# A change to a kernel

A Trainium2 kernel in raw Bass. Each change is traced through the code before it is run; then its result is given, and at the end why.

## The inputs

From the reference program:

~~~python
D_MODEL = 1024
BATCH = 1
SEQ = 512
DEPTH = 4
N_MIXERS = 4
EPS = 1e-6
CONV_WIDTH = 1024
CONV_K = 3
FOX_HEADS = 8
FOX_HEAD_DIM = 128
FOX_WIDTH = FOX_HEADS * FOX_HEAD_DIM
Q_BLOCK = 128
GDN_HEADS = 8
GDN_HEAD_DIM = 128
GDN_WIDTH = GDN_HEADS * GDN_HEAD_DIM
GDN_CONV_K = 4
GDN_CHUNK = 64
SWA_HEADS = 16
SWA_KV_HEADS = 4
SWA_GROUP = SWA_HEADS // SWA_KV_HEADS
SWA_HEAD_DIM = 64
SWA_WIDTH = SWA_HEADS * SWA_HEAD_DIM
SWA_KV_WIDTH = SWA_KV_HEADS * SWA_HEAD_DIM
WINDOW = 128
ROPE_THETA = 10000.0
N_CONV_LAYERS = (DEPTH + 3) // 4
N_FOX_LAYERS = (DEPTH + 2) // 4
N_GDN_LAYERS = (DEPTH + 1) // 4
N_SWA_LAYERS = DEPTH // 4
DEPTH_2 = 1
N_MEM = 256
SB_HEADS = 8
SB_HEAD_DIM = 64
SB_WIDTH = SB_HEADS * SB_HEAD_DIM
ML_HEADS = 4
ML_HEAD_DIM = 128
ML_WIDTH = ML_HEADS * ML_HEAD_DIM
ML_CONV = 4
ML_CHUNK = 128
XA_HEADS = 4
XA_HEAD_DIM = 128
XA_WIDTH = XA_HEADS * XA_HEAD_DIM
N_BRANCH = 3
D_FF = 2816
FF_CONV = 3
IN_TOTAL = sum(IN_SIZES)
_drawn_inputs = setup_inputs
def setup_inputs(seed=0):
    out = dict(first_inputs(seed))
    for name, value in second_inputs(seed + 1).items():
        if name != "x":
            out[name + "_2"] = value
    return out
def setup_inputs(seed=0):
    import zlib
    import numpy as np
    out = dict(_drawn_inputs(seed))
    spreads = {}
    factors = {'swa_sinks': 8.0,
     'g_mix_2': 4.313,
     'ml_conv_b_2': 64.0,
     'ml_b_i_2': 200.0,
     'ml_g_out_2': 34.358,
     'g_mem_2': 8.0,
     'xa_g_q_2': 8.0,
     'xa_g_k_2': 8.0,
     'g_ffn_2': 13.55,
     'ff_conv_b_2': 27.482}
    for name, (base, spread) in spreads.items():
        noise = np.random.default_rng([zlib.crc32(name.encode()), seed]).standard_normal(out[name].shape)
        drawn = base * np.exp(spread * noise) if base else spread * noise
        out[name] = __import__('jax').numpy.asarray(drawn.astype(out[name].dtype))
    for name, factor in factors.items():
        out[name] = (out[name] * factor).astype(out[name].dtype)
    return out
~~~

## The kernel

This version passes the check below. Parts that the changes do not touch are left out, as marked.

~~~python
from contextlib import ExitStack
import numpy as np
import concourse.bass as bass
from concourse import mybir
P = 128
T = 512
D = 1024
NT = T // P
ND = D // P
MEM = 256
FOX_H = GDN_H = 8
ML_H = XA_H = 4
SWA_H, SWA_KV = 16, 4
SB_H = 8
HD = 64
FF = 2816
NF = FF // P
# ... lines 18 to 24 stand in the diff
        tiles[tag or (weight, i)] = len(tiles)
        for k in range(0, kc, KU):
            n = min(KU, kc - k)
            units.append((weight, i, k0 + k, n, cols, operand, tokens, k == 0, k + n == kc, len(tiles) - 1))
    def residual(weight):
        for i in range(ND):
            tile(weight, i, ND, P, "y")
# ... lines 32 to 89 left out
for _n, _k in COL_NAMES:
    COL[_n] = sum(k for _, k in COL_NAMES[:len(COL)])
NCOL = sum(k for _, k in COL_NAMES)
# ... lines 93 to 99 stand in the diff
    m = {"ident": p == f, "ones": p >= 0 * f, "mean_d": (p >= 0 * f) / D, "mean_h": (p >= 0 * f) / P,
         "upper_incl": f >= p, "upper": f > p, "neg_lower_incl": -1.0 * (f <= p), "neg_ones": -1.0 * (p >= 0 * f),
         "causal_add": np.where(f <= p, 0, NEG), "window_add": np.where(f > p, 0, NEG)}
    half = HD // 2
    rot = np.zeros((P, P))
    for o in range(P):
        lo = o % HD < half
        rot[o + half if lo else o - half, o] = -1.0 if lo else 1.0
    m["rot"] = rot
    for g in range(2):
        dup = 1.0 * (p == g * HD + f % HD)
# ... lines 111 to 117 stand in the diff
    freq = (np.float32(10000.0) ** (-np.arange(half, dtype=np.float32) / np.float32(half))).astype(np.float32)
    return np.ascontiguousarray(freq[np.arange(P) % half][:, None])
def block_program(nc, a, out):
    f32, f32r, i32 = mybir.dt.float32, mybir.dt.float32r, mybir.dt.int32
    ALU, ACT, AX = mybir.AluOpType, mybir.ActivationFunctionType, mybir.AxisListType
    mult, add, sub, mx, mn = ALU.mult, ALU.add, ALU.subtract, ALU.max, ALU.min
    with ExitStack() as ctx:
        def sb(name, shape, dt=f32):
            return ctx.enter_context(nc.sbuf_tensor(name, shape, dt))
        sems = {}
        def s(name):
            if name not in sems:
                sems[name] = ctx.enter_context(nc.semaphore(name))
            return sems[name]
        x = sb("x", [P, ND, T])
        xw_hi, xw_lo = sb("xw_hi", [P, ND, T], f32r), sb("xw_lo", [P, ND, T], f32r)
        y_hi, y_lo = sb("y_hi", [P, 12, T], f32r), sb("y_lo", [P, 12, T], f32r)
        raw = sb("raw", [P, RAW, KU * P])
        w_hi, w_lo = sb("w_hi", [P, SPLIT, KU * P], f32r), sb("w_lo", [P, SPLIT, KU * P], f32r)
        rstd = sb("rstd", [P, T])
# ... lines 138 to 144 stand in the diff
        ps_att = ctx.enter_context(nc.psum_tensor("ps_att", [P, 4, T], f32))
        ps_aux = ctx.enter_context(nc.psum_tensor("ps_aux", [P, T], f32))
# ... lines 147 to 160 left out
        def mat(name):
            return mats[:, MAT[name], :]
# ... lines 163 to 167 left out
        def blk(ap, i, n=1):
            return ap[:, i * P:(i + n) * P]
# ... lines 170 to 178 left out
        A = carve()
        conv = dict(c=A(T), u=A(2 + T), t=A(T), b=A(T), z=A(T), s=A(T))
        A = carve()
        fox = dict(q=A(2, T), k=A(2, T), v=A(2, T), z=A(2, T), L=A(NT, T), PT=A(NT, T), cb=A(T), vt=A(NT, P),
                   c=A(T), ab=A(T), r1=A(T), ones=A(T), st=A(3, NT))
        A = carve()
        gdn = dict(q=A(2, T), k=A(2, T), v=A(2, T), z=A(2, T), kb=A(T), qd=A(T), DT=A(T), LT=A(T), LTm=A(T), X=A(T),
                   Tm=A(T), U=A(T), QK=A(T), G=A(T), eG=A(T), beta=A(T), g=A(T), u=A(3 + T), t=A(T), n=A(T),
                   S=A(P), cols=A(4, NT, 8), ea=A(1))
        gdn.update(be=gdn["kb"], el=gdn["qd"], r1=gdn["DT"], r2=gdn["LT"], r3=gdn["LTm"], ones=gdn["X"],
                   kbg=gdn["DT"], kd=gdn["LT"], vb=gdn["LTm"], nwT=gdn["X"], vn=gdn["Tm"])
        A = carve()
        swa = dict(k=A(4, T), vp=A(4, 2, NT * P), cos=A(T), sin=A(T), q=A(T), qr=A(T), z=A(2, T), L=A(NT, 2 * P),
                   PT=A(2, 2 * NT - 1, P), st=A(4, NT), s2=v_tmp[:])
        A = carve()
        mk = A(2 * ND, MEM)
        memx = mk[:, ND:2 * ND, :]
        kv_end = 2 * ND * MEM
        mem_k, mem_v = mk[:, 0:XA_H, :], mk[:, XA_H:2 * XA_H, :]
        A = carve()
# ... lines 199 to 201 left out
        ml.update(g=ml["t2"], ones=ml["rn"], r1=ml["den"])
        A = carve()
# ... lines 204 to 206 left out
        A = carve()
        A(2 * XA_H * MEM)
        xa = dict(q=A(2, T), kn=A(XA_H, MEM), vt=A(XA_H, 2, P), L=A(NT, MEM), PT=A(2, T), t=A(T), n=A(T), st=A(3, NT))
        A = carve()
        mg = dict(m=A(ND, T), sg=A(2, T), t=A(T))
        A = carve()
        ff = dict(v=A(2 + T), g=A(2 + T), tv=A(T), tg=A(2, T), s=A(2, T))
        A = carve()
# ... lines 215 to 224 left out
        def _(sp):
# ... lines 226 to 233 left out
            sp.dma_start(memx.rearrange("p a b -> p (a b)"), a["mem"]).then_inc(s("mem_in"), 16)
            for n, (w, i, k0, kc, c, _, _, _, _, t) in enumerate(UNITS):
                if n >= RAW:
                    sp.wait_ge(s("w_split"), 2 * (n - RAW + 1))
                sp.dma_start(raw[:, n % RAW, 0:kc * c], a[w][i][:, k0 * c:(k0 + kc) * c]).then_inc(s(f"w_raw{n % RAW}"), 16)
# ... lines 239 to 243 left out
        def _(pool):
            for n, (w, i, k0, kc, c, _, _, _, _, t) in enumerate(UNITS):
                pool.wait_ge(s(f"w_raw{n % RAW}"), 16 * (n // RAW + 1))
                if n >= SPLIT:
                    pool.wait_ge(s("unit_done"), n - SPLIT + 1)
                r, h, l = raw[:, n % RAW, 0:kc * c], w_hi[:, n % SPLIT, 0:kc * c], w_lo[:, n % SPLIT, 0:kc * c]
                pool.tensor_scalar(h, r, 1.0, 0.0, mult, add).then_inc(s("w_split"), 1)
                pool.wait_ge(s("w_split"), 2 * n + 1)
                pool.tensor_tensor(l, r, h.bitcast(f32), sub).then_inc(s("w_split"), 1)
        @block.vector
        def _(dve):
            count = {}
            def made(name):
                count[name] = count.get(name, 0) + 1
                return count[name]
            def step(ins):
                ins.then_inc(s("dve_step"), 1)
                dve.wait_ge(s("dve_step"), made("dve_step"))
            def tt(o, p, q, op):
                return dve.tensor_tensor(o, p, q, op)
# ... lines 264 to 270 left out
            def evac(t, dst, n=P, tokens=T, scale=None):
                ps, freed = take(t)
                tt(dst, ps[0:n, 0:tokens], (rstd if scale is None else scale)[0:n, 0:tokens], mult).then_inc(s(freed), 1)
                dve.wait_ge(s(freed), made(freed))
            def split(src, hi, lo, ready):
                step(dve.tensor_copy(hi, src))
                tt(lo, src, hi.bitcast(f32), sub).then_inc(s(ready), 1)
                dve.wait_ge(s(ready), made(ready))
            def normed(m, norm):
                name, base = NORM_COL[norm]
# ... lines 281 to 286 stand in the diff
                    tt(x[:, m, :], x[:, m, :], ps, add).then_inc(s(freed), 1)
# ... lines 288 to 293 stand in the diff
                    step(ts(t, u[:, back:back + T], col(weight, back * stride + j), mult))
                else:
                    step(ts(t, u[:, back:back + T], col(weight, back * stride + j), mult, bias, add))
                for k in range(back):
                    tap = stt(t, u[:, k:k + T], col(weight, k * stride + j), t, mult, add)
                    if k == back - 1 and signal:
                        tap.then_inc(s(signal), 1)
                        dve.wait_ge(s(signal), made(signal))
# ... lines 302 to 311 stand in the diff
                split(v_tmp[:, 0:MEM], memv[0][:, m, :], memv[1][:, m, :], "mem_ready")
            dve.wait_ge(s("mem_sq"), ND)
            step(dve.memset(conv["u"][:, 0:2], 0.0))
            dve.wait_ge(s("rstd_ready"), 1)
# ... lines 316 to 328 left out
            dve.wait_ge(s("rstd_ready"), 2)
# ... lines 330 to 333 left out
            ts(F["r1"][0:8, :], F["r1"][0:8, :], row("fox_b_f", 8), add).then_inc(s("softplus_in"), 1)
# ... lines 335 to 337 left out
            dve.tensor_tensor_scan(F["c"][0:8, :], F["ones"][0:8, :], F["r1"][0:8, :], 0.0, mult, add).then_inc(s("fox_c"), 1)
            dve.wait_ge(s("fox_c"), made("fox_c"))
            for r in range(FOX_H + 1):
# ... lines 341 to 343 left out
                if h >= 0:
                    st = F["st"]
                    dve.wait_ge(s("fox_cb"), h + 1)
                    for i in range(NT):
                        n = (i + 1) * P
                        dve.wait_ge(s("fox_scores"), NT * h + i + 1)
                        stt(F["L"][:, i, 0:n], ps_att[:, i, 0:n], FOX_HD ** -0.5, F["cb"][:, 0:n], mult, sub).then_inc(s("fox_scored"), 1)
# ... lines 351 to 373 left out
                if h >= 0:
                    dve.wait_ge(s("fox_o"), h + 1)
                    dve.wait_ge(s("z_silu"), h + 9)
                    tt(v_tmp[:], ps_aux[:], F["z"][:, h % 2, :], mult).then_inc(s("head_out"), 1)
# ... lines 378 to 380 left out
            dve.wait_ge(s("rstd_ready"), 3)
# ... lines 382 to 389 left out
            ts(F["r2"][R8, :], F["r2"][R8, :], row("gdn_dt_bias", 8), add).then_inc(s("softplus_in"), 1)
# ... lines 391 to 394 left out
            for c in range(NT):
                dve.tensor_tensor_scan(blk(F["g"][R8, :], c), blk(F["ones"][R8, :], c), blk(F["r2"][R8, :], c), 0.0, mult, add).then_inc(s("gdn_cumsum"), 1)
# ... lines 397 to 404 left out
            def gdn_tile(r, part):
# ... lines 406 to 415 left out
                conv_taps(F["t"], F["u"], 4, "gdn_w_conv", 3 * 8, part * 8 + r, signal="gdn_conv")
# ... lines 417 to 421 left out
            def gdn_head(h, fill):
                q_, k_, v_, z_ = (F[n][:, h % 2, :] for n in "qkvz")
# ... lines 424 to 430 stand in the diff
                dve.wait_ge(s("gdn_bcG"), h + 1)
                step(tt(F["qd"], q_, F["eG"], mult))
                step(tt(b4(F["DT"]), b4(F["G"]), colb(3), add))
                ts(F["DT"], F["DT"], 0.0, mn).then_inc(s("gdn_diff"), 1)
                dve.wait_ge(s("gdn_diff"), made("gdn_diff"))
                fill(2)
# ... lines 437 to 464 stand in the diff
                step(tt(b4(F["kd"]), b4(ps_att[:, 0, :]), colb(2), mult))
                tt(b4(F["vb"]), b4(ps_att[:, 3, :]), colb(0), mult).then_inc(s("gdn_vb"), 1)
                dve.wait_ge(s("gdn_vb"), made("gdn_vb"))
                fill(2)
                for c in range(NT):
                    dve.wait_ge(s("gdn_vn"), NT * h + c + 1)
                    dve.tensor_copy(blk(F["vn"], c), blk(ps_att[:, 1, :], c)).then_inc(s("gdn_vn_out"), 1)
                    dve.wait_ge(s("gdn_vn_out"), made("gdn_vn_out"))
                    if c < NT - 1:
                        dve.wait_ge(s("gdn_S"), (NT - 1) * h + c + 1)
                        if c == 0:
                            dve.tensor_copy(F["S"], ps_aux[:, 0:P]).then_inc(s("gdn_state"), 1)
                            dve.wait_ge(s("gdn_state"), made("gdn_state"))
                        else:
                            stt(F["S"], F["S"], F["eG"][:, (c + 1) * P - 1:(c + 1) * P], ps_aux[:, 0:P], mult, add).then_inc(s("gdn_state"), 1)
# ... lines 480 to 483 left out
                stt(v_tmp[:], ps_att[:, 0, :], col("gdn_norm_w"), F["eG"], mult, mult).then_inc(s("gdn_on"), 1)
# ... lines 485 to 487 left out
            for r in range(GDN_H + 1):
                done = [0]
                def fill(n, r=r, done=done):
                    if r < GDN_H:
                        for k in range(done[0], min(done[0] + n, 4 * ND)):
                            if k % ND == ND - 1:
                                gdn_tile(r, k // ND)
                    done[0] += n
# ... lines 496 to 500 left out
            dve.wait_ge(s("rstd_ready"), 4)
# ... lines 502 to 522 left out
            for vt in range(2):
                evac(tile_of("swa_w_in", 10 + vt), F["q"])
                dve.wait_ge(s("swa_vT"), vt + 1)
                for g in range(2):
                    src = ps_aux[:].rearrange("p (b c) -> p b c", b=NT)[:, :, g * HD:(g + 1) * HD]
                    for half in range(2):
                        dst = F["vp"][:, 2 * vt + g, half, :].rearrange("p (b c) -> p b c", b=NT)
                        dve.tensor_copy(dst[:, :, half * HD:(half + 1) * HD], src).then_inc(s("swa_v"), 1)
                        dve.wait_ge(s("swa_v"), made("swa_v"))
            for j in range(ND):
# ... lines 533 to 538 left out
                tt(F["q"], F["q"], F["s2"], add).then_inc(s("swa_q"), 1)
# ... lines 540 to 542 left out
                for half in range(2):
# ... lines 544 to 560 left out
                    tt(F["L"], F["L"], st[:, 3, :].unsqueeze(2).to_broadcast([P, NT, 2 * P]), mult).then_inc(s("swa_p"), 1)
                    dve.wait_ge(s("swa_p"), made("swa_p"))
                    for pairs in range(2):
                        dve.wait_ge(s("swa_ptT"), 2 * n + pairs + 1)
                        b0, nb = (0, 3) if pairs == 0 else (3, 4)
                        dve.tensor_copy(F["PT"][:, half, b0:b0 + nb, :].rearrange("p b c -> p (b c)"),
                                          ps_att[:, 2 * half + pairs, 0:nb * P]).then_inc(s("swa_pt"), 1)
# ... lines 568 to 570 left out
                tt(v_tmp[:], ps_aux[:], F["z"][:, j % 2, :], mult).then_inc(s("head_out"), 1)
                dve.wait_ge(s("head_out"), made("head_out"))
                split(v_tmp[:], y_hi[:, j, :], y_lo[:, j, :], "y_ready")
            for m in range(ND):
                ps, freed = take(tile_of("swa_w_out", m))
                tt(x[:, m, :], x[:, m, :], ps, add).then_inc(s(freed), 1)
# ... lines 577 to 586 stand in the diff
            dve.wait_ge(s("rstd_ready"), 6)
            F = ml
            R4 = slice(0, 4)
# ... lines 590 to 592 left out
            step(ts(F["g"][R4, :], F["g"][R4, :], row("ml_b_i_2", 4), add))
            evac(tile_of("ml_w_f", 0), F["r1"][R4, :], n=ML_H)
            ts(F["r1"][R4, :], F["r1"][R4, :], row("ml_b_f_2", 4), add).then_inc(s("softplus_in"), 1)
# ... lines 596 to 602 left out
            tt(F["m"][R4, :], F["nm"][R4, :], F["m"][R4, :], sub).then_inc(s("rows_ready"), 1)
# ... lines 604 to 607 left out
            for r in range(ML_H + 1):
                h = r - 1
                for part in range(4):
                    if h >= 0:
                        hh, rn, den = F["t2"], F["rn"], F["den"]
                        if part == 0:
                            dve.wait_ge(s("ml_M"), h + 1)
                            for j in range(NT):
                                ts(F["ST"][:, OFF[j]:OFF[j] + T - j * P], F["M"][:, j * P:], F["gc"][:, j, h:h + 1], add, 0.0, mn).then_inc(s("ml_diff"), 1)
                                dve.wait_ge(s("ml_diff"), made("ml_diff"))
                            for j in range(NT):
# ... lines 619 to 621 left out
                                tt(F["ST"][:, OFF[j]:OFF[j] + P], F["ST"][:, OFF[j]:OFF[j] + P], mat("upper_incl"), mult).then_inc(s("ml_st"), 1)
# ... lines 623 to 652 left out
            for r in range(SB_H // 2 + 1):
                j = r - 1
                for part in range(3):
                    if j >= 0:
# ... lines 657 to 663 left out
                        if part < 2:
                            half, n = part, 2 * j + part
# ... lines 666 to 699 left out
            for h in range(XA_H):
# ... lines 701 to 719 left out
                dve.tensor_copy(v_tmp[:], ps_aux[:]).then_inc(s("head_out"), 1)
# ... lines 721 to 723 left out
            for m in range(ND):
                for b, wt in enumerate(("w_sb_out_2", "w_ml_out_2", "w_xa_out_2")):
# ... lines 726 to 730 left out
                    stt(dst, F["sg"][:, n % 2, :], 1.0, ps, add, mult).then_inc(s(freed), 1)
# ... lines 732 to 741 left out
            dve.wait_ge(s("rstd_ready"), 7)
            def down(g):
                for m in range(ND):
                    ps, freed = take(TILES[("down", g, m)])
                    tt(x[:, m, :], x[:, m, :], ps, add).then_inc(s(freed), 1)
# ... lines 747 to 759 left out
        def _(act):
            count = {}
            def made(name):
                count[name] = count.get(name, 0) + 1
                return count[name]
            def step(ins):
                ins.then_inc(s("act_step"), 1)
                act.wait_ge(s("act_step"), made("act_step"))
            def root(o, i, signal):
# ... lines 769 to 791 stand in the diff
                k = norm_no[0]
                for m in range(ND):
                    if tiles:
# ... lines 795 to 804 stand in the diff
                act.wait_ge(bank_read(tile_of("conv_w_in", 3 * ND + j)), reads(tile_of("conv_w_in", 3 * ND + j)))
                if j:
# ... lines 807 to 809 left out
            norm([tile_of("conv_w_out", m) for m in range(ND)])
# ... lines 811 to 816 left out
            for r in range(FOX_H + 1):
                h = r - 1
                st = F["st"]
                if h >= 0:
                    act.wait_ge(s("fox_bc"), h + 1)
                    act.activation(F["cb"], ps_aux[:], ACT.Copy).then_inc(s("fox_cb"), 1)
# ... lines 823 to 829 left out
                    act.activation(F["vt"].rearrange("p a b -> p (a b)"), ps_aux[:], ACT.Copy).then_inc(s("fox_v"), 1)
                    act.wait_ge(s("fox_v"), made("fox_v"))
                    for j in range(1, NT, 2):
                        act.wait_ge(s("fox_pt"), NT * h + j + 1)
                        act.activation(F["PT"][:, j, j * P:], ps_att[:, j, j * P:], ACT.Copy).then_inc(s("fox_pt_act"), 1)
# ... lines 835 to 855 left out
            for c in range(NT):
                act.activation(blk(F["el"][R8, :], c), blk(F["g"][R8, :], c), ACT.Exp, scale=-1.0, bias=F["g"][R8, (c + 1) * P - 1:(c + 1) * P]).then_inc(s("gdn_eg"), 1)
                act.wait_ge(s("gdn_eg"), made("gdn_eg"))
            def gdn_tile(r, part):
# ... lines 860 to 873 left out
                act.wait_ge(s("gdn_silu"), made("gdn_silu"))
                if part < 2:
# ... lines 876 to 882 stand in the diff
                act.wait_ge(s("gdn_bcG"), made("gdn_bcG"))
                act.wait_ge(s("gdn_diff"), h + 1)
# ... lines 885 to 896 stand in the diff
                fill(2)
                for c in range(NT):
                    fill(1)
                act.wait_ge(s("gdn_out"), h + 1)
                act.activation(sq[:, 0, :], ps_att[:, 0, :], ACT.Square).then_inc(s("gdn_osq"), 1)
# ... lines 902 to 904 left out
            for r in range(GDN_H + 1):
                done = [0]
                def fill(n, r=r, done=done):
                    if r < GDN_H:
                        for k in range(done[0], min(done[0] + n, 4 * ND)):
                            if k % ND == ND - 1:
                                gdn_tile(r, k // ND)
                    done[0] += n
# ... lines 913 to 986 left out
            for n in range(SB_H):
                half = n % 2
# ... lines 989 to 1039 left out
        def _(pe):
# ... lines 1041 to 1076 left out
            def tile(n=1):
                for _ in range(n):
                    t = UNITS[at[0]][9]
                    while at[0] < len(UNITS) and UNITS[at[0]][9] == t:
                        project(1)
            aux_reader = [("mats_in", 16)]
            def aux(reader, n):
                last, aux_reader[0] = aux_reader[0], (reader, n)
                return s(last[0]), last[1]
            def mm(o, l, r, start=True, stop=True):
                return pe.matmul(o, l, r, start=start, stop=stop)
            def tr(o, i, n=P):
# ... lines 1089 to 1117 stand in the diff
                b = h % 2
                if r < FOX_H:
                    tile()
                if h >= 0:
                    pe.wait_ge(s("fox_c"), 1)
                    pe.wait_ge(*aux("fox_cb", h + 1))
# ... lines 1124 to 1128 left out
                    for i in range(NT):
                        mm(ps_att[:, i, 0:(i + 1) * P], blk(F["q"][:, b, :], i), F["k"][:, b, 0:(i + 1) * P]).then_inc(s("fox_scores"), 1)
                if r < FOX_H:
                    tile()
                if h >= 0:
                    pe.wait_ge(bank_read(tile_of("fox_w_in", 16 + h)), reads(tile_of("fox_w_in", 16 + h)))
                    pe.wait_ge(*aux("fox_v", h + 1))
# ... lines 1136 to 1141 left out
                if h >= 0:
                    pe.wait_ge(s("fox_scored"), NT * (h + 1))
                    for j in range(NT):
                        for i in range(j, NT):
                            pe.wait_ge(s("fox_p"), NT * h + i + 1)
                            last = tr(blk(ps_att[:, j, :], i), blk(F["L"][:, i, :], j))
# ... lines 1148 to 1151 left out
                if h >= 0:
                    pe.wait_ge(*aux("head_out", h + 1))
                    for j in range(NT):
                        pe.wait_ge(s("fox_pt_act" if j % 2 else "fox_pt_dve"), 2 * h + j // 2 + 1)
# ... lines 1156 to 1164 stand in the diff
            for i, name in enumerate(("beta", "be", "el", "r2")):
                for c in range(NT):
                    last = tr(ps_aux[:, (i * NT + c) * 8:(i * NT + c + 1) * 8], blk(F[name][0:8, :], c), n=8)
                    if i == 3 and c == NT - 1:
                        last.then_inc(s("rows_turned"), 1)
            def gdn_tile(r, part):
                if part in (1, 2):
                    pe.wait_ge(s("gdn_sq"), 2 * r + part)
                    pe.wait_ge(*aux("gdn_rn", 2 * r + part))
                    mm(ps_aux[:], mat("ones"), sq[:, 1, :]).then_inc(s("gdn_ss"), 1)
            def four(o, l, r, start=True, stop=True):
                for c in range(NT):
                    last = mm(blk(o, c), l(c), r(c), start, stop)
                return last
            def gdn_head(h, fill):
                q_, k_, v_, z_ = (F[n][:, h % 2, :] for n in "qkvz")
                X, Y, Z, V = (ps_att[:, i, :] for i in range(4))
                B = lambda name: (lambda c: blk(F[name], c))
                pe.wait_ge(s("gdn_on"), h)
# ... lines 1184 to 1220 stand in the diff
                for c in range(NT):
                    last = mm(blk(Y, c), blk(F["U"], c), blk(F["vb"], c), True, not c)
                    if not (c):
                        last.then_inc(s("gdn_vn"), 1)
                    if c:
                        pe.wait_ge(s("gdn_nw"), h + 1)
                        pe.wait_ge(s("gdn_state"), (NT - 1) * h + c)
                        mm(blk(Y, c), blk(F["nwT"], c), F["S"], False, True).then_inc(s("gdn_vn"), 1)
                        mm(blk(X, c), F["S"], blk(F["qd"], c), True, False)
                    pe.wait_ge(s("gdn_vn_out"), NT * h + c + 1)
                    if c < NT - 1:
                        pe.wait_ge(*aux("gdn_state", (NT - 1) * h + c + 1))
                        mm(ps_aux[:, 0:P], blk(F["kd"], c), blk(F["vn"], c)).then_inc(s("gdn_S"), 1)
# ... lines 1234 to 1237 left out
                pe.wait_ge(*aux("gdn_rno", h + 1))
                pe.wait_ge(s("gdn_osq"), h + 1)
                mm(ps_aux[:], mat("mean_h"), sq[:, 0, :]).then_inc(s("gdn_oss"), 1)
            for r in range(GDN_H + 1):
                done = [0]
                def fill(n, r=r, done=done):
                    if r < GDN_H:
                        for k in range(done[0], min(done[0] + n, 4 * ND)):
                            project(1)
                            if k % ND == ND - 1:
                                gdn_tile(r, k // ND)
                    done[0] += n
# ... lines 1250 to 1258 stand in the diff
                t = tile_of("swa_w_in", 8 + kt)
                pe.wait_ge(bank_read(t), reads(t))
# ... lines 1261 to 1263 left out
                for g in range(2):
                    mm(ps_att[:, 2 * g, :], mat(f"dup{g}"), F["q"])
                    mm(ps_att[:, 2 * g + 1, :], mat(f"duprot{g}"), F["q"]).then_inc(s("swa_kdup"), 1)
                tile()
            for vt in range(2):
                pe.wait_ge(bank_read(tile_of("swa_w_in", 10 + vt)), reads(tile_of("swa_w_in", 10 + vt)))
                pe.wait_ge(*aux("swa_v", 4 * (vt + 1)))
# ... lines 1271 to 1275 left out
            for j in range(ND):
                pe.wait_ge(bank_read(tile_of("swa_w_in", j)), reads(tile_of("swa_w_in", j)))
                pe.wait_ge(*aux("swa_q", j + 1))
                mm(ps_aux[:], mat("rot"), F["qr"]).then_inc(s("swa_qrot"), 1)
                pe.wait_ge(s("swa_q"), j + 1)
                for half in range(2):
# ... lines 1282 to 1284 left out
                    if j:
                        pe.wait_ge(s("swa_pt"), 2 * (2 * (j - 1) + half + 1))
# ... lines 1287 to 1305 left out
                pe.wait_ge(*aux("head_out", j + 9))
                pe.wait_ge(s("swa_pt"), 4 * (j + 1))
                for i in range(NT):
                    steps = [(half, b) for half in range(2) for b in ((i - 1, i) if i else (0,))]
                    for k, (half, b) in enumerate(steps):
                        piece = 0 if i == 0 else 2 * i - 1 + (b == i)
# ... lines 1312 to 1321 stand in the diff
            pe.wait_ge(*aux("columns", 2))
            for j in range(NT):
                last = tr(ps_aux[:, j * 4:(j + 1) * 4], blk(F["g"][0:4, :], j), n=4)
                if j == NT - 1:
                    last.then_inc(s("rows_turned"), 1)
            for r in range(ML_H + 1):
                h = r - 1
                b = h % 2
                for part in range(4):
                    if h >= 0:
                        if part == 0:
                            pe.wait_ge(*aux("ml_M", h + 1))
# ... lines 1334 to 1338 left out
                            for j in range(NT):
                                if j == 3:
                                    pe.wait_ge(s("ml_em"), h + 1)
                                mm(ps_att[:, j, j * P:], blk(F["k"][:, b, :], j), F["q"][:, b, j * P:]).then_inc(s("ml_scores"), 1)
                        if part == 1:
                            pe.wait_ge(bank_read(tile_of("w_ml", 2 * ML_H + h)), reads(tile_of("w_ml", 2 * ML_H + h)))
                            pe.wait_ge(*aux("ml_v", h + 1))
# ... lines 1346 to 1358 left out
                        if part == 3:
                            pe.wait_ge(*aux("ml_rn", h + 1))
                            pe.wait_ge(s("ml_sq"), h + 1)
                            mm(ps_aux[:], mat("mean_h"), sq[:, 0, :]).then_inc(s("ml_ss"), 1)
# ... lines 1363 to 1365 left out
            for r in range(SB_H // 2 + 1):
                j = r - 1
                for part in range(3):
                    if j >= 0:
                        if part == 0:
                            pe.wait_ge(bank_read(tile_of("w_sb", 8 + j)), reads(tile_of("w_sb", 8 + j)))
                            pe.wait_ge(*aux("sb_v", 2 * r))
# ... lines 1373 to 1397 left out
                        if part == 2:
                            pe.wait_ge(s("sb_W"), 2 * NT * (j + 1))
                            pe.wait_ge(*aux("head_out", j + 17))
# ... lines 1401 to 1409 left out
            for h in range(XA_H):
                pe.wait_ge(*aux("xa_krn", h + 1))
                pe.wait_ge(s("xa_ksq"), h + 1)
                mm(ps_aux[:, 0:MEM], mat("mean_h"), sq[:, 0, 0:MEM]).then_inc(s("xa_kss"), 1)
                pe.wait_ge(*aux("xa_v", h + 1))
# ... lines 1415 to 1419 left out
            for h in range(XA_H):
                pe.wait_ge(*aux("xa_qrn", h + 1))
                pe.wait_ge(s("xa_qsq"), h + 1)
                mm(ps_aux[:], mat("mean_h"), sq[:, 1, :]).then_inc(s("xa_qss"), 1)
# ... lines 1424 to 1433 left out
                for b in range(2):
                    for i in range(NT):
                        last = tr(blk(ps_att[:, 2 + b, :], i), F["L"][:, i, b * P:(b + 1) * P])
# ... lines 1437 to 1439 left out
                pe.wait_ge(*aux("head_out", h + 21))
                for b in range(2):
                    last = mm(ps_aux[:], F["vt"][:, h, b, :], F["PT"][:, b, :], not b, bool(b))
# ... lines 1443 to 1451 stand in the diff
    return np.ascontiguousarray(v.reshape(-1, P).T)
def weight_tiles(w, cols=P):
# ... lines 1454 to 1485 left out
~~~

## The check

Each version is built for the chip and then run in the instruction-level simulator with its race detector on. The run must end, and the outputs must be finite and agree with the reference within bounds. A version can fail by a data race, a semaphore race, a deadlock, NaN or inf, wrong values, a read of memory that it has not written, or a refusal by the build. The simulator fills memory that was never written with NaN and refuses most reads of bytes that still belong to an earlier tile.

## Change 1, to the kernel above

~~~diff
--- before.py
+++ after.py
@@ -18,7 +18,7 @@
 EPS = 1e-6
 NEG = -1e30
 KU = 8
-RAW, SPLIT, BANKS = 4, 3, 3
+RAW, SPLIT, BANKS = 3, 3, 3
 def stream():
     units, tiles = [], {}
     def tile(weight, i, kc, cols, operand, tokens=T, k0=0, tag=None):
@@ -93,7 +93,7 @@
 ROW_NAMES = ["fox_b_f", "gdn_a_log", "gdn_dt_bias", "ml_b_i_2", "ml_b_f_2"]
 MATS = ["ident", "ones", "mean_d", "mean_h", "upper_incl", "upper", "neg_lower_incl", "neg_ones",
         "causal_add", "window_add", "rot"] + [f"dup{g}" for g in range(2)] + [f"duprot{g}" for g in range(2)] \
-    + [f"level{l}" for l in range(7)]
+    + ["level0"] + [f"lower{l}" for l in range(1, 7)]
 MAT = {n: i for i, n in enumerate(MATS)}
 def constants():
     p, f = np.arange(P)[:, None], np.arange(P)[None, :]
@@ -111,7 +111,11 @@
         m[f"dup{g}"], m[f"duprot{g}"] = dup, dup @ rot
     for l in range(7):
         s = 1 << l
-        m[f"level{l}"] = (p // (2 * s) == f // (2 * s)) & (p % (2 * s) < s) & (f % (2 * s) >= s)
+        pair = (p // (2 * s) == f // (2 * s)) & (p % (2 * s) < s) & (f % (2 * s) >= s)
+        if l:
+            m[f"lower{l}"] = pair.T
+        else:
+            m["level0"] = pair
     return np.ascontiguousarray(np.stack([m[n].astype(np.float32) for n in MATS], axis=1).reshape(P, -1))
 def inv_freq():
     half = HD // 2
@@ -138,7 +142,7 @@
         cols, mats = sb("cols", [P, NCOL]), sb("mats", [P, len(MATS), P])
         rows = sb("rows", [8, len(ROW_NAMES)])
         freq, sinks = sb("freq", [P, 1]), sb("sinks", [P, SWA_H])
-        v_tmp, sq = sb("v_tmp", [P, T]), sb("sq", [P, 2, T])
+        v_tmp, sq = sb("v_tmp", [P, T]), sb("sq", [P, 3, T])
         ARENA = 12560
         arena = sb("arena", [P, ARENA])
         ps_lin = ctx.enter_context(nc.psum_tensor("ps_lin", [P, BANKS, T], f32))
@@ -281,6 +285,11 @@
                 ts(v_tmp[:], x[:, m, :], col(name, base + m), mult).then_inc(s("x_ready"), 1)
                 dve.wait_ge(s("x_ready"), made("x_ready"))
                 split(v_tmp[:], xw_hi[:, m, :], xw_lo[:, m, :], "xw_ready")
+            def add_square(k, m):
+                if m:
+                    dve.wait_ge(s("sq_ready"), ND * k + m + 1)
+                    tt(sq[:, 0, :], sq[:, 0, :], sq[:, 1 + m % 2, :], add).then_inc(s("sq_added"), 1)
+                    dve.wait_ge(s("sq_added"), made("sq_added"))
             def residual(tiles, norm):
                 for m in range(ND):
                     ps, freed = take(tiles[m])
@@ -288,6 +297,9 @@
                     dve.wait_ge(s(freed), made(freed))
                     if norm is not None:
                         normed(m, norm)
+                    if m and norm is not None:
+                        add_square(norm if norm < 4 else 6, m - 1)
+                add_square(norm if norm < 4 else 6, ND - 1)
             def conv_taps(t, u, taps, weight, stride, j, bias=None, signal=None):
                 back = taps - 1
                 if bias is None:
@@ -302,10 +314,15 @@
                     else:
                         step(tap)
             dve.wait_ge(s("cols_in"), 16)
+            dve.wait_ge(s("x_in"), 16 * ND)
             for m in range(ND):
-                dve.wait_ge(s("x_in"), 16 * ND)
                 normed(m, 0)
+                add_square(0, m)
             dve.wait_ge(s("mem_in"), 16)
+            for m in range(1, ND):
+                dve.wait_ge(s("mem_sq"), m + 1)
+                tt(sq[:, 0, 0:MEM], sq[:, 0, 0:MEM], sq[:, 1 + m % 2, 0:MEM], add).then_inc(s("mem_added"), 1)
+                dve.wait_ge(s("mem_added"), m)
             memv = y_hi[:, 8:12, :].rearrange("p a (c t) -> p (a c) t", t=MEM), y_lo[:, 8:12, :].rearrange("p a (c t) -> p (a c) t", t=MEM)
             for m in range(ND):
                 step(ts(v_tmp[:, 0:MEM], memx[:, m, :], col("g_mem_2", m), mult))
@@ -424,7 +441,7 @@
                 b4 = lambda ap: ap.rearrange("p (c t) -> p c t", c=NT)
                 wide = lambda name: mat(name).unsqueeze(1).to_broadcast([P, NT, P])
                 colb = lambda i: F["cols"][:, i, :, h:h + 1].to_broadcast([P, NT, P])
-                fill(3)
+                fill(2)
                 dve.wait_ge(s("gdn_bc"), 2 * h + 2)
                 tt(F["kb"], k_, ps_att[:, 1, :], mult).then_inc(s("gdn_kb"), 1)
                 dve.wait_ge(s("gdn_kb"), made("gdn_kb"))
@@ -437,28 +454,29 @@
                 dve.wait_ge(s("gdn_A"), 2 * h + 1)
                 dve.wait_ge(s("gdn_decay"), h + 1)
                 step(tt(F["LT"], ps_att[:, 0, :], F["DT"], mult))
-                tt(b4(F["LTm"]), b4(F["LT"]), wide("level0"), mult).then_inc(s("gdn_lt"), 1)
-                dve.wait_ge(s("gdn_lt"), made("gdn_lt"))
-                tt(b4(F["U"]), wide("ident"), b4(F["LTm"]), sub).then_inc(s("gdn_U"), 1)
-                dve.wait_ge(s("gdn_U"), made("gdn_U"))
+                step(tt(b4(F["LTm"]), b4(F["LT"]), wide("level0"), mult))
+                for g in range(2):
+                    half = slice(g * 2 * P, (g + 1) * 2 * P)
+                    pair = lambda ap: ap[:, half].rearrange("p (c t) -> p c t", c=2)
+                    tt(pair(F["U"]), mat("ident").unsqueeze(1).to_broadcast([P, 2, P]), pair(F["LTm"]), sub).then_inc(s("gdn_U"), 1)
                 dve.wait_ge(s("gdn_A"), 2 * h + 2)
-                step(tt(F["QK"], ps_att[:, 1, :], F["DT"], mult))
+                tt(F["QK"], ps_att[:, 1, :], F["DT"], mult).then_inc(s("gdn_QK"), 1)
+                dve.wait_ge(s("gdn_QK"), h + 1)
                 step(tt(b4(F["QK"]), b4(F["QK"]), wide("upper_incl"), mult))
-                dve.wait_ge(s("gdn_T0"), h + 1)
-                tt(b4(F["Tm"]), wide("ident"), b4(ps_att[:, 2, :]), sub).then_inc(s("gdn_T"), 1)
-                dve.wait_ge(s("gdn_T"), made("gdn_T"))
+                fill(1)
                 for l in range(1, 7):
-                    tt(b4(F["LTm"]), b4(F["LT"]), wide(f"level{l}"), mult).then_inc(s("gdn_lt"), 1)
-                    dve.wait_ge(s("gdn_lt"), made("gdn_lt"))
+                    for g in range(2):
+                        half = slice(g * 2 * P, (g + 1) * 2 * P)
+                        pair = lambda ap: ap[:, half].rearrange("p (c t) -> p c t", c=2)
+                        dve.wait_ge(s("gdn_XT"), 12 * h + 2 * l - 1 + g)
+                        tt(pair(F["X"]), ps_att[:, 2 * g, 0:2 * P].rearrange("p (c t) -> p c t", c=2), mat(f"lower{l}").unsqueeze(1).to_broadcast([P, 2, P]), mult).then_inc(s("gdn_X"), 1)
+                    fill(1)
+                    for g in range(2):
+                        half = slice(g * 2 * P, (g + 1) * 2 * P)
+                        dve.wait_ge(s("gdn_XU"), 12 * h + 2 * l - 1 + g)
+                        tt(F["U"][:, half], F["U"][:, half], ps_att[:, 2 * g + 1, 0:2 * P], sub).then_inc(s("gdn_U"), 1)
                     fill(2)
-                    if l < 6:
-                        dve.wait_ge(s("gdn_TX"), 5 * h + l)
-                        tt(F["Tm"], F["Tm"], ps_att[:, 1, :], sub).then_inc(s("gdn_T"), 1)
-                        dve.wait_ge(s("gdn_T"), made("gdn_T"))
-                    dve.wait_ge(s("gdn_XU"), 6 * h + l)
-                    tt(F["U"], F["U"], ps_att[:, 2, :], sub).then_inc(s("gdn_U"), 1)
-                    dve.wait_ge(s("gdn_U"), made("gdn_U"))
-                    fill(2)
+                fill(1)
                 dve.wait_ge(s("gdn_tok"), h + 1)
                 tt(b4(F["kbg"]), b4(ps_att[:, 0, :]), colb(1), mult).then_inc(s("gdn_kbg"), 1)
                 dve.wait_ge(s("gdn_kbg"), made("gdn_kbg"))
@@ -577,10 +595,14 @@
                 dve.wait_ge(s(freed), made(freed))
                 ts(xf[:, m, :], x[:, m, :], col("final_norm_w", m), mult).then_inc(s("x_ready"), 1)
                 dve.wait_ge(s("x_ready"), made("x_ready"))
+                if m:
+                    add_square(4, m - 1)
+            add_square(4, ND - 1)
             dve.wait_ge(s("rstd_ready"), 5)
             for m in range(ND):
                 step(tt(x[:, m, :], xf[:, m, :], rstd[:], mult))
                 normed(m, 4)
+                add_square(5, m)
             dve.wait_ge(s("rstd_mem"), 1)
             for i in range(ND):
                 evac(tile_of("w_mem_kv_2", i), (mem_k if i < XA_H else mem_v)[:, i % XA_H, :], tokens=MEM, scale=rstd_mem)
@@ -769,23 +791,23 @@
                 step(act.activation(o, i, ACT.Ln, bias=EPS))
                 act.activation(o, o, ACT.Exp, scale=-0.5).then_inc(s(signal), 1)
                 act.wait_ge(s(signal), made(signal))
-            def square(o, i, n, signal):
-                if n >= 2:
-                    act.wait_ge(s("ss_done"), n - 1)
-                act.activation(o, i, ACT.Square).then_inc(s(signal), 1)
-                act.wait_ge(s(signal), made(signal))
+            def square(k, m):
+                if m == 0 and k:
+                    act.wait_ge(s("ss_done"), k)
+                if m > 2:
+                    act.wait_ge(s("sq_added"), (ND - 1) * k + m - 2)
+                act.activation(sq[:, 1 + m % 2 if m else 0, :], x[:, m, :], ACT.Square).then_inc(s("sq_ready"), 1)
+            act.wait_ge(s("x_in"), 16 * ND)
             for m in range(ND):
-                act.wait_ge(s("x_in"), 16 * ND)
-                square(sq[:, m % 2, :], x[:, m, :], m, "sq_ready")
-            act.wait_ge(s("ss_done"), ND)
+                square(0, m)
+            act.wait_ge(s("ss_done"), 1)
             root(rstd[:], ps_aux[:], "rstd_ready")
             act.wait_ge(s("mem_in"), 16)
             for m in range(ND):
-                if m >= 2:
-                    act.wait_ge(s("mem_ss"), m - 1)
-                act.activation(sq[:, m % 2, 0:MEM], memx[:, m, :], ACT.Square).then_inc(s("mem_sq"), 1)
-                act.wait_ge(s("mem_sq"), made("mem_sq"))
-            act.wait_ge(s("mem_ss"), ND)
+                if m > 2:
+                    act.wait_ge(s("mem_added"), m - 2)
+                act.activation(sq[:, 1 + m % 2 if m else 0, 0:MEM], memx[:, m, :], ACT.Square).then_inc(s("mem_sq"), 1)
+            act.wait_ge(s("mem_ss"), 1)
             root(rstd_mem[:], ps_aux[:, 0:MEM], "rstd_mem")
             norm_no = [1]
             def norm(tiles=None):
@@ -795,10 +817,8 @@
                         act.wait_ge(bank_read(tiles[m]), reads(tiles[m]))
                     else:
                         act.wait_ge(s("x_ready"), ND * k + m + 1)
-                    if m == 0:
-                        act.wait_ge(s("mem_ss"), ND)
-                    square(sq[:, m % 2, :], x[:, m, :], ND * k + m, "sq_ready")
-                act.wait_ge(s("ss_done"), ND * (k + 1))
+                    square(k, m)
+                act.wait_ge(s("ss_done"), k + 1)
                 root(rstd[:], ps_aux[:], "rstd_ready")
                 norm_no[0] += 1
             for j in range(ND):
@@ -876,7 +896,7 @@
                     act.activation(sq[:, 1, :], dst, ACT.Square).then_inc(s("gdn_sq"), 1)
                     act.wait_ge(s("gdn_sq"), made("gdn_sq"))
             def gdn_head(h, fill):
-                fill(3)
+                fill(2)
                 act.wait_ge(s("gdn_bc"), 2 * h + 1)
                 step(act.activation(F["G"], ps_att[:, 0, :], ACT.Copy))
                 act.activation(F["eG"], ps_att[:, 0, :], ACT.Exp).then_inc(s("gdn_bcG"), 1)
@@ -885,12 +905,16 @@
                 act.activation(F["DT"], F["DT"], ACT.Exp).then_inc(s("gdn_decay"), 1)
                 act.wait_ge(s("gdn_decay"), made("gdn_decay"))
                 fill(2)
-                for l in range(1, 7):
-                    act.wait_ge(s("gdn_XT"), 6 * h + l)
-                    act.activation(F["X"], ps_att[:, 0, :], ACT.Copy).then_inc(s("gdn_X"), 1)
-                    act.wait_ge(s("gdn_X"), made("gdn_X"))
+                for l in range(6):
+                    for g in range(2):
+                        half = slice(g * 2 * P, (g + 1) * 2 * P)
+                        act.wait_ge(s("gdn_UT"), 12 * h + 2 * l + g + 1)
+                        act.activation(F["Tm"][:, half], ps_att[:, 2 * g, 0:2 * P], ACT.Copy).then_inc(s("gdn_T"), 1)
+                    if l == 0:
+                        fill(1)
+                    fill(1)
                     fill(2)
-                    fill(2)
+                fill(1)
                 act.wait_ge(s("gdn_w"), h + 1)
                 act.activation(F["nwT"], ps_att[:, 2, :], ACT.Copy, scale=-1.0).then_inc(s("gdn_nw"), 1)
                 act.wait_ge(s("gdn_nw"), made("gdn_nw"))
@@ -1089,29 +1113,19 @@
                 return pe.transpose(o, i, mat("ident")[0:n, 0:n])
             def spread(o, rws, n, h):
                 return mm(o, mat("ident")[0:n, h:h + 1].to_broadcast([n, P]), rws[0:n, :])
-            def sum_squares(k, m):
-                if m == 0:
-                    pe.wait_ge(*aux("rstd_ready", k + 1))
-                pe.wait_ge(s("sq_ready"), ND * k + m + 1)
-                mm(ps_aux[:], mat("mean_d"), sq[:, m % 2, :], m == 0, m == ND - 1).then_inc(s("ss_done"), 1)
-            def residual(norm, last_now=False):
-                for m in range(ND):
-                    tile()
-                    if m and norm is not None:
-                        sum_squares(norm, m - 1)
-                if last_now:
-                    sum_squares(norm, ND - 1)
+            def sum_squares(k):
+                pe.wait_ge(*aux("rstd_ready", k + 1))
+                pe.wait_ge(s("sq_added"), (ND - 1) * (k + 1))
+                mm(ps_aux[:], mat("mean_d"), sq[:, 0, :]).then_inc(s("ss_done"), 1)
             pe.wait_ge(s("mats_in"), 16)
-            for m in range(ND):
-                sum_squares(0, m)
+            sum_squares(0)
             pe.wait_ge(*aux("rstd_mem", 1))
-            for m in range(ND):
-                pe.wait_ge(s("mem_sq"), m + 1)
-                mm(ps_aux[:, 0:MEM], mat("mean_d"), sq[:, m % 2, 0:MEM], m == 0, m == ND - 1).then_inc(s("mem_ss"), 1)
+            pe.wait_ge(s("mem_added"), ND - 1)
+            mm(ps_aux[:, 0:MEM], mat("mean_d"), sq[:, 0, 0:MEM]).then_inc(s("mem_ss"), 1)
             tile(4 * ND)
-            residual(1)
+            tile(ND)
             tile()
-            sum_squares(1, ND - 1)
+            sum_squares(1)
             F = fox
             for r in range(FOX_H + 1):
                 h = r - 1
@@ -1156,9 +1170,9 @@
                         last = mm(ps_aux[:, j * P:], F["vt"][:, j, :], F["PT"][:, j, j * P:], j == 0, j == NT - 1)
                         if j == NT - 1:
                             last.then_inc(s("fox_o"), 1)
-            residual(2)
+            tile(ND)
             tile(2)
-            sum_squares(2, ND - 1)
+            sum_squares(2)
             F = gdn
             pe.wait_ge(s("rows_ready"), 1)
             pe.wait_ge(*aux("columns", 1))
@@ -1184,37 +1198,46 @@
                 pe.wait_ge(s("gdn_vn_out"), NT * h)
                 spread(X, F["g"], 8, h).then_inc(s("gdn_bc"), 1)
                 spread(Y, F["beta"], 8, h).then_inc(s("gdn_bc"), 1)
-                fill(3)
+                fill(2)
                 pe.wait_ge(s("gdn_kb"), h + 1)
                 pe.wait_ge(s("gdn_bcG"), h + 1)
                 four(X, lambda c: blk(k_, c), B("kb")).then_inc(s("gdn_A"), 1)
                 four(Y, lambda c: blk(k_, c), lambda c: blk(q_, c)).then_inc(s("gdn_A"), 1)
                 fill(2)
-                pe.wait_ge(s("gdn_lt"), 7 * h + 1)
                 pe.wait_ge(s("gdn_nw"), h)
-                for c in range(NT):
-                    last = tr(blk(Z, c), blk(F["LTm"], c))
-                    if c == NT - 1:
-                        last.then_inc(s("gdn_T0"), 1)
-                for l in range(1, 7):
-                    pe.wait_ge(s("gdn_lt"), 7 * h + l + 1)
-                    pe.wait_ge(s("gdn_T"), 6 * h + l)
-                    four(X, B("LTm"), B("Tm")).then_inc(s("gdn_XT"), 1)
-                    fill(2)
-                    pe.wait_ge(s("gdn_X"), 6 * h + l)
-                    pe.wait_ge(s("gdn_U"), 7 * h + l)
+                pe.wait_ge(s("gdn_QK"), h + 1)
+                for l in range(7):
+                    if l:
+                        for g in range(2):
+                            pe.wait_ge(s("gdn_T"), 12 * h + 2 * l - 1 + g)
+                            for c in (2 * g, 2 * g + 1):
+                                last = mm(blk(ps_att[:, 2 * g, :], c % 2), blk(F["LT"], c), blk(F["Tm"], c))
+                            last.then_inc(s("gdn_XT"), 1)
+                        fill(1)
+                        for g in range(2):
+                            pe.wait_ge(s("gdn_X"), 12 * h + 2 * l - 1 + g)
+                            for c in (2 * g, 2 * g + 1):
+                                last = mm(blk(ps_att[:, 2 * g + 1, :], c % 2), blk(F["X"], c), blk(F["U"], c))
+                            last.then_inc(s("gdn_XU"), 1)
+                        fill(2)
                     if l < 6:
-                        four(Y, B("U"), B("X")).then_inc(s("gdn_TX"), 1)
-                    four(Z, B("X"), B("U")).then_inc(s("gdn_XU"), 1)
-                    fill(2)
+                        for g in range(2):
+                            pe.wait_ge(s("gdn_U"), 14 * h + 2 * l + 1 + g)
+                            for c in (2 * g, 2 * g + 1):
+                                last = tr(blk(ps_att[:, 2 * g, :], c % 2), blk(F["U"], c))
+                            last.then_inc(s("gdn_UT"), 1)
+                    if l == 0:
+                        fill(1)
+                fill(1)
                 for c in range(NT):
                     tr(blk(X, c), blk(k_, c))
+                pe.wait_ge(s("gdn_U"), 14 * h + 14)
                 for c in range(NT):
                     last = tr(blk(V, c), blk(v_, c))
                     if c == NT - 1:
                         last.then_inc(s("gdn_tok"), 1)
                 pe.wait_ge(s("gdn_kbg"), h + 1)
-                pe.wait_ge(s("gdn_U"), 7 * h + 7)
+                pe.wait_ge(s("gdn_U"), 14 * h + 14)
                 four(Z, B("kbg"), B("U")).then_inc(s("gdn_w"), 1)
                 fill(2)
                 pe.wait_ge(s("gdn_vb"), h + 1)
@@ -1250,9 +1273,9 @@
                 if r:
                     gdn_head(r - 1, fill)
                 fill(max(0, 4 * ND - done[0]))
-            residual(3)
+            tile(ND)
             tile()
-            sum_squares(3, ND - 1)
+            sum_squares(3)
             F = swa
             tile()
             for kt in range(2):
@@ -1312,10 +1335,10 @@
                         last = mm(blk(ps_aux, i), blk(F["vp"][:, j // 2, half, :], b), F["PT"][:, half, piece, :], k == 0, k == len(steps) - 1)
                         if i == NT - 1 and k == len(steps) - 1:
                             last.then_inc(s("swa_o"), 1)
-            residual(4, last_now=True)
             tile(ND)
-            for m in range(ND):
-                sum_squares(5, m)
+            sum_squares(4)
+            tile(ND)
+            sum_squares(5)
             tile(2)
             F = ml
             pe.wait_ge(s("rows_ready"), 2)
@@ -1443,9 +1466,9 @@
                     if b:
                         last.then_inc(s("xa_o"), 1)
             tile(6 * ND)
-            residual(6)
+            tile(ND)
             tile()
-            sum_squares(6, ND - 1)
+            sum_squares(6)
             while at[0] < len(UNITS):
                 project(1)
 def column(v):
~~~

### Trace

**Step 1. Hunks in order.**
1. `RAW` goes from 4 to 3: the `raw` ring, semaphores `w_raw0..2`, and SP's wait.
2. `MATS`: `level1..6` become `lower1..6`, and the count stays 18.
3. `constants`: `pair.T` for `l` in 1..6.
4. `sq` grows from 2 to 3 slots.
5. DVE gets `add_square` (`sq_added`), called in `residual`, the first norm and norms 4 and 5. The memory norm gets `mem_added`.
6. DVE `gdn_head`: `LTm` only at level 0, `X` is now written by DVE, `U` goes in halves, `gdn_QK` is added, and the fills change.
7. ACT: `square` loses its self-wait and uses new slots. `Tm` is now written by ACT, in halves.
8. PE: `sum_squares(k)` is one matmul and `residual` becomes `tile(ND)`. The GDN level loop uses banks 0/2 for transposes and XT, and banks 1/3 for XU.

**Step 2. Weight ring and space.** Unit 3 reuses slot 0 after `w_split >= 2*(3-3+1) = 2`, and unit n waits 2(n-2), so both reads of unit n-3 are complete. Pool waits `16*(n//RAW+1)` on the same modulus. `raw` loses 8*128*4 = 4096 bytes per partition and `sq` gains 2048, so space shrinks.

**Step 3. Slots of the norm squares.** ACT writes m=0 to slot 0, m=1 to slot 2, m=2 to slot 1, m=3 to slot 2. Does m=3 overwrite a live square? It waits `sq_added >= 7k+1`, which is the add of m=1. At m=7 it waits 7k+5, the add of m=5, which shared slot 2. DVE at m waits `sq_ready >= 8k+m+1`. At m=1 that is 8k+2; ACT is strict FIFO and both increments are its own, so slot 0 is written too. The adds read and rewrite slot 0, each followed by a wait on its own count. Seven adds per norm match PE's `7*(k+1)`.

**Step 4. Across norms.** At m=0 ACT waits `ss_done >= k`, PE's single increment per norm; that matmul followed all adds of norm k-1, so slots 1 and 2 are free as well. The memory pass starts after `ss_done` 1. Its m=3 waits `mem_added` 1 and m=7 waits 5. PE waits for 7, and ACT waits `mem_ss` 1 before `root`. The removed `mem_ss` wait in `norm` is covered by that one in queue order.

**Step 5. Can the residual adds deadlock?** In iteration m DVE updates x, releases the bank, then adds m-1. ACT's square of m-1 needs bank m-1 read (done) and `sq_added` 7k+m-3 (made in iteration m-2). PE only projects meanwhile and needs banks that DVE releases before the add. `tile(2)` after the FOX output occupies two of three banks before `sum_squares(2)`, so no read of a GDN tile is needed first.

Norm 4 ends with `add_square(4, 7)`, giving 35 adds. `sum_squares(4)` precedes the memory tiles, so `rstd_ready` 5 can arrive. For norm 5, DVE raises `x_ready` to 41+m, ACT waits `40+m+1`, and the adds reach 42. DVE then drains the eight memory tiles and PE reaches `sum_squares(5)`. ACT overwrites `rstd` only after those adds, which follow DVE's reads of it.

**Step 6. `norm` being None.** The last line of `residual` in DVE, `norm if norm < 4 else 6`, would raise for None. Every removed PE residual call had a number (1, 2, 3, 4, 6), and the final down projection has its own function. The DVE calls stand in unseen lines. With index 5 at the merge, k is 6, matching `sum_squares(6)`.

**Step 7. The algebra of the levels.** `LT` is now unmasked in XT. For level l, `LT.T @ Tm` at row i in the lower half and column j in the upper half of a pair sums only over j's s-block, because `Tm` is block diagonal. Those entries of `LT.T` are exactly the old masked ones. `pair.T` keeps p in the lower half and f in the upper, the right orientation. `X.T @ U` equals the old Z term. `DT` is exp of a value capped at 0, so products with the zeros stay finite. `U` starts as ident minus the level-0 part, and `Tm` is its transpose.

**Step 8. Counts.** `gdn_U` has 14 per head: l=0 waits 14h+1 and 14h+2; l=1 waits 14h+3 and 14h+4; l=5 waits 14h+11 and 14h+12; the last wait is 14h+14. `gdn_UT` has 12: ACT waits 12h+1..12h+12. `gdn_T`, `gdn_XT`, `gdn_X` and `gdn_XU` at l=1 use 12h+1 and 12h+2, and at l=6 12h+11 and 12h+12. Each agrees with its producer's order.

**Step 9. Banks.** UT g=0 at l=0 writes bank 0 after `gdn_U` 14h+1, behind DVE's `LT` read. Bank 2's old reader is ACT's `nwT` copy, closed by `gdn_nw` h. XT overwrites bank 2g after `gdn_T`. XU at l=1 writes bank 1 after `gdn_QK` h+1; bank 3's old reader is covered by `gdn_vb` of the previous head. Later XU follows UT's `gdn_U` wait. UT at l follows `gdn_X` for the same g. After l=6, V in bank 3 waits `gdn_U` 14h+14, and banks 0 and 2 had their `gdn_X` waits. Each matmul has `start` true and nothing accumulates, so cleared bits do not matter.

**Step 10. SBUF reuse without self-waits.** DVE updates `U` at level l after reading its own earlier write with no direct wait. The Trainium skill's VectorE page warns that DRAIN does not order this. Here DVE waits `gdn_XU`, which PE raised after its `gdn_U` wait for the earlier level, so the write is complete.

`Tm` half g is rewritten after UT, which PE issued behind the XT that read it; the TensorE page has matmuls complete in program order. `X` half g is rewritten after the next XT, behind the last XU. Aliases: `vn` over `Tm` is written after `gdn_vn`; the next head's `Tm` comes after UT, behind the `vn` matmuls. `nwT` over `X` follows `gdn_w`. `kd` over `LT` follows XU of l=6, hence its XT.

**Step 11. Fills.** PE: 2, 2, 1, six times (1, 2), 1 = 24. DVE: 2, 2, 1, six times (1, 2), 1 = 24. ACT: 2, 2, 1, six times (1, 2), 1 = 24. The crossings at 8, 16 and 24 fall in the second fill of l=1, the second fill of l=4, and the last fill.

At 8, ACT has finished `Tm` for PE's l=1 before it blocks in `gdn_tile`. DVE reaches its tile after `U` of l=1, and PE projects before its next UT: no cycle. At 16, PE needs `gdn_sq` 2r+1, made at the first crossing. ACT then totals 24+2+4 = 30 and the fourth tile falls to the closing fill; PE prints that fill, while those of DVE and ACT are unseen.

**Step 12. Operands.** The new `X` and `U` operations have at most one PSUM input and fp32 output in SBUF, on DVE. All PE outputs are 128 columns inside one bank. The new semaphores each have one producing engine.

**Step 13. Weighing.** No fault was found. The riskiest new access is the halved `U` update, closed by `dve.wait_ge(s("gdn_XU"), 12 * h + 2 * l - 1 + g)`. The remaining doubt is the unseen `residual` calls and trailing fills. The forecast is a pass.

Verdict before the run: it passes the check (chance of passing: 88 in 100).

### Result

The version passed the check.

## Why change 1 passed

A near version failed with a data race:

~~~text
PsumBankConflict: PSUM bank conflict (core 0): Activation READ(ps_att) and the earlier PE WRITE(ps_att) both use PSUM bank 4, partitions 0-31, and nothing orders them: the earlier instruction is PE instruction #2320 and engine Activation is only synchronized with PE instructions through #2318.
Prior Instruction I-12348 :  PE Matmult out=[dt.float32@ps_att_set+896:[[2048, 128], [1, 128]]] in=[dt.float32@mats_set:[[2816, 128], [1, 128]], dt.float32@arena_set+8064:[[12560, 128], [1, 128]]] start_tensor_calc=True stop_tensor_calc=True is_transpose=True tile_size=(128, 128) tile_position=(0, 0)  update:S[gdn_UT]++1
[cut]
~~~

From that version to this one:

~~~diff
--- before.py
+++ after.py
@@ -470,10 +470,10 @@
                         pair = lambda ap: ap[:, half].rearrange("p (c t) -> p c t", c=2)
                         dve.wait_ge(s("gdn_XT"), 12 * h + 2 * l - 1 + g)
-                        tt(pair(F["X"]), pair(ps_att[:, 0, :]), mat(f"lower{l}").unsqueeze(1).to_broadcast([P, 2, P]), mult).then_inc(s("gdn_X"), 1)
+                        tt(pair(F["X"]), ps_att[:, 2 * g, 0:2 * P].rearrange("p (c t) -> p c t", c=2), mat(f"lower{l}").unsqueeze(1).to_broadcast([P, 2, P]), mult).then_inc(s("gdn_X"), 1)
                     fill(1)
                     for g in range(2):
                         half = slice(g * 2 * P, (g + 1) * 2 * P)
                         dve.wait_ge(s("gdn_XU"), 12 * h + 2 * l - 1 + g)
-                        tt(F["U"][:, half], F["U"][:, half], ps_att[:, 2, half], sub).then_inc(s("gdn_U"), 1)
+                        tt(F["U"][:, half], F["U"][:, half], ps_att[:, 2 * g + 1, 0:2 * P], sub).then_inc(s("gdn_U"), 1)
                     fill(2)
                 fill(1)
@@ -910,5 +910,5 @@
                         half = slice(g * 2 * P, (g + 1) * 2 * P)
                         act.wait_ge(s("gdn_UT"), 12 * h + 2 * l + g + 1)
-                        act.activation(F["Tm"][:, half], ps_att[:, 1, half], ACT.Copy).then_inc(s("gdn_T"), 1)
+                        act.activation(F["Tm"][:, half], ps_att[:, 2 * g, 0:2 * P], ACT.Copy).then_inc(s("gdn_T"), 1)
                     if l == 0:
                         fill(1)
@@ -1212,5 +1212,5 @@
                             pe.wait_ge(s("gdn_T"), 12 * h + 2 * l - 1 + g)
                             for c in (2 * g, 2 * g + 1):
-                                last = mm(blk(X, c), blk(F["LT"], c), blk(F["Tm"], c))
+                                last = mm(blk(ps_att[:, 2 * g, :], c % 2), blk(F["LT"], c), blk(F["Tm"], c))
                             last.then_inc(s("gdn_XT"), 1)
                         fill(1)
@@ -1218,5 +1218,5 @@
                             pe.wait_ge(s("gdn_X"), 12 * h + 2 * l - 1 + g)
                             for c in (2 * g, 2 * g + 1):
-                                last = mm(blk(Z, c), blk(F["X"], c), blk(F["U"], c))
+                                last = mm(blk(ps_att[:, 2 * g + 1, :], c % 2), blk(F["X"], c), blk(F["U"], c))
                             last.then_inc(s("gdn_XU"), 1)
                         fill(2)
@@ -1225,5 +1225,5 @@
                             pe.wait_ge(s("gdn_U"), 14 * h + 2 * l + 1 + g)
                             for c in (2 * g, 2 * g + 1):
-                                last = tr(blk(Y, c), blk(F["U"], c))
+                                last = tr(blk(ps_att[:, 2 * g, :], c % 2), blk(F["U"], c))
                             last.then_inc(s("gdn_UT"), 1)
                     if l == 0:
@@ -1232,4 +1232,5 @@
                 for c in range(NT):
                     tr(blk(X, c), blk(k_, c))
+                pe.wait_ge(s("gdn_U"), 14 * h + 14)
                 for c in range(NT):
                     last = tr(blk(V, c), blk(v_, c))
~~~

The easiest place to break was the two-half pipeline of the level loop, where one engine reads half 0 while PE writes half 1. The rule, from the Trainium skill's PSUM page and from the message, is that two engines must be ordered per bank and quadrant, even on disjoint columns.

The near version put both transposed halves in bank 1 of `ps_att`: `tr(blk(Y, c), blk(F["U"], c))`, read by `ps_att[:, 1, half]`. Offset 896 is 512 + 384, that is block 3 of that bank (PSUM bank 4, after the three `ps_lin` banks). ACT's half-0 read was ordered only through #2318; #2320 wrote block 3 for half 1 with nothing ordering it.

Here PE writes `blk(ps_att[:, 2 * g, :], c % 2)` and ACT reads `ps_att[:, 2 * g, 0:2 * P]`, so the halves sit in banks 0 and 2. XT uses the same pair and XU uses banks 1 and 3. The near version's XT halves shared bank 0 and its XU halves bank 2, likely the same hazard with DVE. Reuse of each bank is ordered by `gdn_T`, `gdn_X` and `gdn_U`. Because bank 3 now holds XU, the added `pe.wait_ge(s("gdn_U"), 14 * h + 14)` keeps the V transposes behind DVE's last read.

The trace in hindsight. The forecast was right. Step 9 decided it: it followed the waits on reuse of all four banks. It did not say that placing the halves in separate banks is what allows the overlap, and step 13 named the SBUF `U` update as the riskiest access instead.

Step 1: "the count stays 18" is false: 11 + 2 + 2 + 7 = 22 matrices, matching the stride 2816 = 22 * 128 in the message.
Step 12: "All PE outputs are 128 columns" is false: `sum_squares` writes 512 and the memory norm 256, each still within one bank.

Step 6 guessed at index 5 in an unseen DVE call, and step 11 left the closing fills of DVE and ACT open. The pass settles both for the simulator; a chip run is not run.

To carry over. When a PSUM stage is split into halves so that a reader of one half overlaps PE's write of the other, check that the halves lie in different banks, or at least in different quadrants, and that the next write to each bank and quadrant waits for its last reader.
